# Reworked start-up: input and first weight loads split over two DMA queues, residual and hi/lo input parts taken straight from PSUM, and a reordered first FFN tile

A Trainium2 kernel in raw Bass, reviewed for correctness before it was run.

## The reference

~~~python
import jax, jax.numpy as jnp
from jax import lax
import numpy as np
D_MODEL = 1024
BATCH = 1
SEQ = 256
DEPTH = 2
N_META = 16
N_MIXERS = 2
D_FF = 2816
CONV_WIDTH = 3
GLA_HEADS = 4
GLA_DK = D_MODEL // 2
GLA_DV = D_MODEL
GLA_HEAD_K = GLA_DK // GLA_HEADS
GLA_HEAD_V = GLA_DV // GLA_HEADS
GLA_GATE_RANK = 16
GLA_GATE_NORMALIZER = 16.0
GLA_CHUNK = 64
DEEPNORM_ALPHA = (2.0 * DEPTH) ** 0.25
DEEPNORM_BETA = (8.0 * DEPTH) ** -0.25
LN_EPS = 1e-5
RMS_EPS = 1e-6
N_CONV_LAYERS = (DEPTH + 1) // 2
N_GLA_LAYERS = DEPTH // 2
kernel_name = "hybrid_shortconv_gla_macaron_deepnorm"
def layer_norm(x, gain, bias):
    xf = x.astype(jnp.float32)
    mu = jnp.mean(xf, axis=-1, keepdims=True)
    var = jnp.mean(jnp.square(xf - mu), axis=-1, keepdims=True)
    y = (xf - mu) * lax.rsqrt(var + LN_EPS) * gain.astype(jnp.float32) + bias.astype(jnp.float32)
    return y.astype(x.dtype)
def swiglu_ffn(h, w_in, w_out):
    gate, up = jnp.split(h @ w_in, 2, axis=-1)
    return (jax.nn.silu(gate) * up) @ w_out
def short_conv_mixer(h, w_in, w_conv, w_out):
    bgate, cgate, u = jnp.split(h @ w_in, 3, axis=-1)
    u = cgate * u
    L = u.shape[1]
    up = jnp.pad(u, ((0, 0), (CONV_WIDTH - 1, 0), (0, 0)))
    conv = w_conv[0] * up[:, 0:L]
    for tap in range(1, CONV_WIDTH):
        conv = conv + w_conv[tap] * up[:, tap:tap + L]
    return (bgate * conv) @ w_out
def gla_mixer(h, w_in, w_gate_up, b_gate, norm_w, w_out):
    bsz, L, _ = h.shape
    f32 = jnp.float32
    splits = [GLA_DK, 2 * GLA_DK, 2 * GLA_DK + GLA_DV, 2 * GLA_DK + 2 * GLA_DV]
    q, k, v, g, gz = jnp.split(h @ w_in, splits, axis=-1)
    log_a = jax.nn.log_sigmoid((gz @ w_gate_up + b_gate).astype(f32)) / GLA_GATE_NORMALIZER
    q = q.astype(f32) * (GLA_HEAD_K ** -0.5)
    k = k.astype(f32)
    v = v.astype(f32)
    pad = (-L) % GLA_CHUNK
    padw = ((0, 0), (pad, 0), (0, 0))
    q, k, v, log_a = (jnp.pad(t, padw) for t in (q, k, v, log_a))
    Lp = L + pad
    nc = Lp // GLA_CHUNK
    def to_chunks(t, d):
        return t.reshape(bsz, nc, GLA_CHUNK, GLA_HEADS, d).transpose(1, 0, 3, 2, 4)
    q = to_chunks(q, GLA_HEAD_K)
    k = to_chunks(k, GLA_HEAD_K)
    v = to_chunks(v, GLA_HEAD_V)
    b = jnp.cumsum(to_chunks(log_a, GLA_HEAD_K), axis=3)
    b_ref = b[:, :, :, GLA_CHUNK // 2:GLA_CHUNK // 2 + 1, :]
    b_last = b[:, :, :, -1:, :]
    scores = jnp.einsum('nbhik,nbhjk->nbhij', q * jnp.exp(b - b_ref), k * jnp.exp(b_ref - b))
    causal = jnp.tril(jnp.ones((GLA_CHUNK, GLA_CHUNK), dtype=bool))
    scores = jnp.where(causal, scores, 0.0)
    o_intra = jnp.einsum('nbhij,nbhjv->nbhiv', scores, v)
    q_inter = q * jnp.exp(b)
    k_state = k * jnp.exp(b_last - b)
    decay = jnp.exp(b_last[:, :, :, 0, :])
    def step(state, xs):
        qi, ks, vi, dec = xs
        o = jnp.einsum('bhck,bhkv->bhcv', qi, state)
        state = dec[..., None] * state + jnp.einsum('bhck,bhcv->bhkv', ks, vi)
        return state, o
    s0 = jnp.zeros((bsz, GLA_HEADS, GLA_HEAD_K, GLA_HEAD_V), f32)
    _, o_inter = lax.scan(step, s0, (q_inter, k_state, v, decay))
    o = (o_intra + o_inter).transpose(1, 0, 3, 2, 4).reshape(bsz, Lp, GLA_HEADS, GLA_HEAD_V)[:, pad:]
    o = o * lax.rsqrt(jnp.mean(jnp.square(o), axis=-1, keepdims=True) + RMS_EPS) * norm_w.astype(f32)
    o = o.reshape(bsz, L, GLA_DV).astype(h.dtype) * jax.nn.silu(g)
    return o @ w_out
def setup_inputs(seed: int = 0) -> dict:
    key = jax.random.key(seed)
    ks = jax.random.split(key, 16)
    nrm = jax.random.normal
    D, F = D_MODEL, D_FF
    gla_in_width = 2 * GLA_DK + 2 * GLA_DV + GLA_GATE_RANK
    return {
        "x": nrm(ks[0], (BATCH, SEQ, D), jnp.float32),
        "meta_tokens": nrm(ks[1], (N_META, D), jnp.float32),
        "ln_gain": 1.0 + 0.02 * nrm(ks[2], (DEPTH, 3, D), jnp.float32),
        "ln_bias": 0.02 * nrm(ks[3], (DEPTH, 3, D), jnp.float32),
        "ffn_w_in": nrm(ks[4], (DEPTH, 2, D, 2 * F), jnp.float32) * D ** -0.5,
        "ffn_w_out": nrm(ks[5], (DEPTH, 2, F, D), jnp.float32) * (F ** -0.5 * DEEPNORM_BETA),
        "conv_w_in": nrm(ks[6], (N_CONV_LAYERS, D, 3 * D), jnp.float32) * D ** -0.5,
        "conv_w": nrm(ks[7], (N_CONV_LAYERS, CONV_WIDTH, D), jnp.float32) * CONV_WIDTH ** -0.5,
        "conv_w_out": nrm(ks[8], (N_CONV_LAYERS, D, D), jnp.float32) * (D ** -0.5 * DEEPNORM_BETA),
        "gla_w_in": nrm(ks[9], (N_GLA_LAYERS, D, gla_in_width), jnp.float32) * D ** -0.5,
        "gla_w_gate_up": nrm(ks[10], (N_GLA_LAYERS, GLA_GATE_RANK, GLA_DK), jnp.float32) * GLA_GATE_RANK ** -0.5,
        "gla_b_gate": 0.01 * nrm(ks[11], (N_GLA_LAYERS, GLA_DK), jnp.float32),
        "gla_norm_w": 1.0 + 0.02 * nrm(ks[12], (N_GLA_LAYERS, GLA_HEAD_V), jnp.float32),
        "gla_w_out": nrm(ks[13], (N_GLA_LAYERS, GLA_DV, D), jnp.float32) * (GLA_DV ** -0.5 * DEEPNORM_BETA),
    }
def reference(x, meta_tokens, ln_gain, ln_bias, ffn_w_in, ffn_w_out, conv_w_in, conv_w, conv_w_out,
              gla_w_in, gla_w_gate_up, gla_b_gate, gla_norm_w, gla_w_out):
    bsz = x.shape[0]
    meta = jnp.broadcast_to(meta_tokens[None].astype(x.dtype), (bsz, N_META, D_MODEL))
    h = jnp.concatenate([meta, x], axis=1)
    for i in range(DEPTH):
        h = layer_norm(DEEPNORM_ALPHA * h + 0.5 * swiglu_ffn(h, ffn_w_in[i, 0], ffn_w_out[i, 0]),
                       ln_gain[i, 0], ln_bias[i, 0])
        j = i // N_MIXERS
        if i % N_MIXERS == 0:
            mix = short_conv_mixer(h, conv_w_in[j], conv_w[j], conv_w_out[j])
        else:
            mix = gla_mixer(h, gla_w_in[j], gla_w_gate_up[j], gla_b_gate[j], gla_norm_w[j], gla_w_out[j])
        h = layer_norm(DEEPNORM_ALPHA * h + mix, ln_gain[i, 1], ln_bias[i, 1])
        h = layer_norm(DEEPNORM_ALPHA * h + 0.5 * swiglu_ffn(h, ffn_w_in[i, 1], ffn_w_out[i, 1]),
                       ln_gain[i, 2], ln_bias[i, 2])
    return h[:, N_META:]
_drawn_inputs = setup_inputs
def setup_inputs(seed=0):
    import zlib
    import numpy as np
    out = dict(_drawn_inputs(seed))
    spreads = {}
    factors = {'gla_b_gate': 8.0, 'gla_norm_w': 8.0}
    for name, (base, spread) in spreads.items():
        noise = np.random.default_rng([zlib.crc32(name.encode()), seed]).standard_normal(out[name].shape)
        drawn = base * np.exp(spread * noise) if base else spread * noise
        out[name] = __import__('jax').numpy.asarray(drawn.astype(out[name].dtype))
    for name, factor in factors.items():
        out[name] = (out[name] * factor).astype(out[name].dtype)
    return out
~~~

## The kernel before

This version passed the check below.

Parts that the change does not touch are left out, as marked.

~~~python
from contextlib import ExitStack
import concourse.bass as bass
from concourse import mybir
F32 = mybir.dt.float32
F32R = mybir.dt.float32r
ALU = mybir.AluOpType
ACT = mybir.ActivationFunctionType
P = 128
LN_EPS = 1e-5
RMS_EPS = 1e-6
RAW = 4
RING = 8
KU = 8
FOLD = 4
def hybrid_trunk(nc, x, meta_tokens, ln_gain, ln_bias, ffn_w_in, ffn_w_out, conv_w_in, conv_w,
                 conv_w_out, gla_w_in, gla_w_gate_up, gla_b_gate, gla_norm_w, gla_w_out, out):
    _, SEQ, D = x.shape
    META = meta_tokens.shape[0]
    DEPTH = ln_gain.shape[0]
    F = ffn_w_out.shape[2]
    TAPS = conv_w.shape[1]
    RANK, DK = gla_w_gate_up.shape[1:]
    T = META + SEQ
    KD = D // P
    KF = F // P
    HEADS = DK // P
    VT = KD // HEADS
    HV = VT * P
    CH = 64
    NC = SEQ // CH
    KT0 = META + (NC - 1) * CH
    ALPHA = (2.0 * DEPTH) ** 0.25
    SETS = 3
    PAIRS = 4
    assert D == KU * P and META < CH // 2 and gla_norm_w.shape[1] == HV and DEPTH == 2
    FFN_IN, FFN_OUT = 2 * KF, 3 * KD
    K_PARTS = [(0, 8), (8, 16), (16, KF)]
    GLA_TILES = 1 + KD // 2 + KD // 2 + KD + KD
# ... lines 39 to 43 left out
    UNITS = at
    CONV_PARTS = (1, 2, 0)
    FFN_NORM = [0, 2, 3, 5]
    CONV_NORM, GLA_NORM = 1, 4
    LAST_NORM = 3 * DEPTH - 1
    ctx = ExitStack()
    with ctx:
        def sb(name, shape, dt=F32):
            return ctx.enter_context(nc.sbuf_tensor(name, shape, dt))
        def sem(name):
            return ctx.enter_context(nc.semaphore(name))
# ... lines 55 to 84 left out
        with ExitStack() as inner:
            mid_hi = inner.enter_context(nc.sbuf_tensor("mid_hi", [P, KF, T], F32R))
            mid_lo = inner.enter_context(nc.sbuf_tensor("mid_lo", [P, KF, T], F32R))
        with ExitStack() as first:
            x_tok = first.enter_context(nc.sbuf_tensor("x_tok", [P, SEQ // P, D], F32))
            meta_tok = first.enter_context(nc.sbuf_tensor("meta_tok", [META, D], F32))
            const_rows = first.enter_context(nc.sbuf_tensor("const_rows", [P, P], F32))
        with ExitStack() as final:
            out_tok = final.enter_context(nc.sbuf_tensor("out_tok", [P, SEQ // P, D], F32))
        with ExitStack() as conv:
            cu = conv.enter_context(nc.sbuf_tensor("cu", [P, 2, TAPS - 1 + T], F32))
            u_sb = conv.enter_context(nc.sbuf_tensor("u_sb", [P, 2, T], F32))
            conv_t = conv.enter_context(nc.sbuf_tensor("conv_t", [P, 2, T], F32))
            yc_hi = conv.enter_context(nc.sbuf_tensor("yc_hi", [P, KD, T], F32R))
            yc_lo = conv.enter_context(nc.sbuf_tensor("yc_lo", [P, KD, T], F32R))
        gla = ctx.enter_context(ExitStack())
        def gb(name, shape, dt=F32):
            return gla.enter_context(nc.sbuf_tensor(name, shape, dt))
# ... lines 103 to 108 left out
        BLOCKS = 1 + NC // 2
# ... lines 110 to 121 left out
        with ExitStack() as raw_stage:
            zg_hi = raw_stage.enter_context(nc.sbuf_tensor("zg_hi", [P, KD, T + 2], F32R))
            zg_lo = raw_stage.enter_context(nc.sbuf_tensor("zg_lo", [P, KD, T + 2], F32R))
# ... lines 125 to 130 left out
        y_t = q_pos[:, 0:2, :]
        gzT = sb("gzT", [RANK + 1, T])
        gate_up = sb("gate_up", [RANK + 1, DK])
        cum = sb("cum", [P, P])
        pick = sb("pick", [P, P])
        bank = [ctx.enter_context(nc.psum_tensor(f"bank{i}", [P, 512], F32)) for i in range(8)]
        raw_landed = [sem(f"raw_landed{i}") for i in range(RAW)]
        hi_split, lo_split, unit_used = sem("hi_split"), sem("lo_split"), sem("unit_used")
        rows_landed, gate_landed = sem("rows_landed"), sem("gate_landed")
        meta_landed, x_landed = sem("meta_landed"), [sem("x_landed0"), sem("x_landed1")]
        ident_zeroed, masks_set, fills_done = sem("ident_zeroed"), sem("masks_set"), sem("fills_done")
        consts_turned, consts_ready = sem("consts_turned"), sem("consts_ready")
        x_turned, h0_ready = sem("x_turned"), sem("h0_ready")
        xhi_ready, xlo_ready, resid_ready = sem("xhi_ready"), sem("xlo_ready"), sem("resid_ready")
        zghi_ready, zglo_ready, fold_cols = sem("zghi_ready"), sem("zglo_ready"), sem("fold_cols")
        fold_step, fold_ready, alpha_bias_ready = sem("fold_step"), sem("fold_ready"), sem("alpha_bias_ready")
        silu_ready, prod_ready = sem("silu_ready"), sem("prod_ready")
        midhi_ready, mid_ready = sem("midhi_ready"), sem("mid_ready")
        z_ready, shift_meaned, shift_copied = sem("z_ready"), sem("shift_meaned"), sem("shift_copied")
        shifted, sq_ready, total_ready, totals_ready = sem("shifted"), sem("sq_ready"), sem("total_ready"), sem("totals_ready")
        stat_ready, mean_copied, meansq_ready = sem("stat_ready"), sem("mean_copied"), sem("meansq_ready")
        z_summed, sq_summed = sem("z_summed"), sem("sq_summed")
        mean_filled, z0_rounded = sem("mean_filled"), sem("z0_rounded")
        first_centred = sem("first_centred")
        centred, var_ready, std_ready, rstd_ready = sem("centred"), sem("var_ready"), sem("std_ready"), sem("rstd_ready")
# ... lines 156 to 171 left out
        RMS_BANKS = (6, 7, 4, 5)
        Y_CHUNKS = {21: (0, 1), 22: (2, 3), 23: (4, 5), 24: (6, 7)}
# ... lines 174 to 190 left out
            return slice(0, META) if c == 0 else slice((c - 1) % 2 * CH, ((c - 1) % 2 + 1) * CH)
        def outer_tile(c):
            i, first = [(6, 0), (6, HV), (4, 0), (7, 0)][c]
            return bank[i][:, first:first + HV]
        def body(c):
            return slice((c - 1) * CH, c * CH)
        block = ctx.enter_context(nc.Block())
        @block.sync
        def _(sp):
            def load(n, source):
                if n >= RAW:
                    sp.wait_ge(lo_split, n + 1 - RAW)
                elif n in (1, 2):
                    sp.wait_ge(x_landed[n - 1], 16)
                cols = source.shape[-1]
                dst = raw[:, n % RAW, :].rearrange("p (k c) -> p k c", c=P)[:, 0:source.shape[1], 0:cols]
                sp.dma_start(dst, source).then_inc(raw_landed[n % RAW], 16)
            def columns(w):
                return w.rearrange("(k p) n -> p k n", p=P)
            def load_ffn(f, n0):
                w_in = columns(ffn_w_in[f // 2, f % 2])
                w_out = columns(ffn_w_out[f // 2, f % 2])
                for t in range(KF):
                    load(n0 + 2 * t, w_in[:, :, t * P:(t + 1) * P])
                    load(n0 + 2 * t + 1, w_in[:, :, F + t * P:F + (t + 1) * P])
                for j in range(KD):
                    for u, (k0, k1) in enumerate(K_PARTS):
                        load(n0 + FFN_IN + 3 * j + u, w_out[:, k0:k1, j * P:(j + 1) * P])
            sp.dma_start(x_tok[:, :, 0:D // 2], x[0].rearrange("(b p) d -> p b d", p=P)[:, :, 0:D // 2]).then_inc(x_landed[0], 16)
            load_ffn(0, unit0["f0"])
            n = unit0["conv"]
            w = columns(conv_w_in[0])
            for m in range(KD):
                for u, part in enumerate(CONV_PARTS):
                    load(n + 3 * m + u, w[:, :, part * D + m * P:part * D + (m + 1) * P])
            w = columns(conv_w_out[0])
            for m in range(KD):
                load(n + 3 * KD + m, w[:, :, m * P:(m + 1) * P])
            load_ffn(1, unit0["f1"])
            load_ffn(2, unit0["f2"])
            n = unit0["gla"]
# ... lines 232 to 240 left out
            for part in range(3):
                sp.wait_ge(out_copied, part + 1)
                b, cols = part % 2, slice(part // 2 * D // 2, (part // 2 + 1) * D // 2)
                sp.dma_start(out[0, b * P:(b + 1) * P, cols], out_tok[:, b, cols]).then_inc(out_stored, 16)
            sp.wait_ge(out_stored, 16 * 4)
        @block.gpsimd
        def _(pool):
# ... lines 248 to 258 left out
            for n in range(2):
                pool.wait_ge(hi_split, n + 1)
                if n:
                    pool.wait_ge(lo_split, n)
                nc.gpsimd.tensor_tensor(w_lo[:, n, :], raw[:, n, :], w_hi[:, n, :].bitcast(F32),
                                        ALU.subtract).then_inc(lo_split, 1)
# ... lines 265 to 308 left out
            def apply_decays(h):
                pool.wait_ge(exps_ready, 5 * h + 1)
                pool.wait_ge(gla_evac, 1 + HEADS)
                if h >= 2:
                    pool.wait_ge(k_turned, h - 1)
                nc.gpsimd.tensor_tensor(k_st[:, h % 2, :], kT[:, h, 0:KT0], e_last[:], ALU.mult).then_inc(kst_ready, 1)
                pool.wait_ge(exps_ready, 5 * h + 4)
                pool.wait_ge(gla_evac, 1 + 2 * HEADS)
                nc.gpsimd.tensor_tensor(q_pos[:, h, :], qT[:, h, :], e_buf[:, 0, :], ALU.mult).then_inc(decayed, 1)
                pool.wait_ge(kst_ready, h + 1)
                nc.gpsimd.tensor_tensor(kT[:, h, META:T], kT[:, h, META:T], e_buf[:, 1, :], ALU.mult)
                pool.wait_ge(decayed, 2 * h + 1)
                nc.gpsimd.tensor_tensor(qT[:, h, :], qT[:, h, :], e_buf[:, 2, :], ALU.mult).then_inc(decayed, 1)
            def mask_scores(h):
                if h:
# ... lines 324 to 330 left out
            def gate_output(m):
                pool.wait_ge(gla_evac, 2 + 2 * HEADS + KD + m)
                pool.wait_ge(o_scaled, m + 1)
                if m >= 2:
                    pool.wait_ge(y_ready, m - 1)
                nc.gpsimd.tensor_tensor(y_t[:, m % 2, :], o_sb[:, m, :], silu_out[:, m, :], ALU.mult).then_inc(y_step, 1)
            for h in range(HEADS):
                apply_decays(h)
                mask_scores(h)
            for m in range(KD):
                gate_output(m)
            add_up(GLA_NORM, SEQ)
            centre(GLA_NORM, SEQ)
            add_up(LAST_NORM, SEQ)
            centre(LAST_NORM, SEQ)
        @block.scalar
        def _(act):
            def split_hi(n):
                if n >= RING:
                    act.wait_ge(unit_used, n + 1 - RING)
                act.wait_ge(raw_landed[n % RAW], (n // RAW + 1) * 16)
                nc.scalar.activation(w_hi[:, n % RING, :], raw[:, n % RAW, :], ACT.Copy).then_inc(hi_split, 1)
            def square_chunk(q, mo, n_tok):
                cols = tokens(n_tok)
                if mo == 0:
                    act.wait_ge(shifted, q + 1)
                    nc.scalar.activation(total_sq[:, cols], resid[:, 0, cols], ACT.Square).then_inc(sq_ready, 1)
                    return
                act.wait_ge(z_ready, KD * q + mo + 1)
                if mo >= 2:
                    act.wait_ge(totals_ready, (KD - 2) * q + mo - 1)
                elif q:
                    act.wait_ge(stat_ready, 2 * q)
                nc.scalar.activation(sq[:, mo % 2, cols], resid[:, slice(mo, mo + 1), cols],
# ... lines 365 to 370 left out
            def take_residual(q, k, n_tok):
                cols = tokens(n_tok)
                act.wait_ge(xlo_ready, KD * (q + 1) + k + 1)
                nc.scalar.activation(resid[:, k, cols], resid[:, k, cols], ACT.Identity, scale=ALPHA,
                                     bias=alpha_bias[:, q * KD + k:q * KD + k + 1]).then_inc(resid_ready, 1)
            def normalise(q, n_tok, late=None, early=None):
                cols = tokens(n_tok)
                act.wait_ge(stat_ready, 2 * q + 1)
                nc.scalar.activation(mean_sq[:, cols], bank[4][:, 0:n_tok], ACT.Square).then_inc(meansq_ready, 1)
                nc.scalar.activation(mean[:, cols], bank[4][:, 0:n_tok], ACT.Copy).then_inc(mean_copied, 1)
                act.wait_ge(var_ready, q + 1)
                nc.scalar.activation(std[:, cols], var[:, cols], ACT.Sqrt, bias=eps[:, 0:1]).then_inc(std_ready, 1)
                if late is not None:
                    split_hi(late + RING)
                for k in range(KD):
# ... lines 386 to 390 left out
                    nc.scalar.activation(x_hi[:, k, cols], resid[:, k, cols], ACT.Identity,
                                         bias=ln_bias_col(q, k)).then_inc(xhi_ready, 1)
                    if k == 2 and early is not None:
                        early()
# ... lines 395 to 404 left out
            def out_projection(q, n0, parts, n_tok, early=None):
# ... lines 406 to 434 left out
                for mo in range(KD):
                    chunk(mo)
            def ffn(f, n0, n_tok, q, early=None):
                cols = tokens(n_tok)
                def silu(t):
                    g = KF * f + t
                    if q is not None and 2 * t < FOLD:
# ... lines 442 to 444 left out
                        return
                    act.wait_ge(unit_used, n0 + 2 * t + 1)
                    if g >= SETS:
                        act.wait_ge(mid_ready, g - SETS + 1)
                    nc.scalar.activation(silu_g[:, t % SETS, cols], bank[2 * (t % PAIRS)][:, 0:n_tok],
                                         ACT.Silu).then_inc(silu_ready, 1)
                def tile(t):
                    n = n0 + 2 * t
                    split_hi(n + RING)
# ... lines 454 to 459 left out
                    for u in range(1, 4):
                        split_hi(n0 + u + RING)
                else:
                    split_hi(n0 + RING)
                    silu(0)
                    split_hi(n0 + 1 + RING)
                    split_hi(n0 + 2 + RING)
                    silu(1)
                    split_hi(n0 + 3 + RING)
                for t in range(2, KF):
                    tile(t)
                out_projection(FFN_NORM[f], n0 + FFN_IN, 3, n_tok, early)
            act.dma_start(meta_tok[:], meta_tokens).then_inc(meta_landed, 16)
            act.dma_start(x_tok[:, :, D // 2:], x[0].rearrange("(b p) d -> p b d", p=P)[:, :, D // 2:]).then_inc(x_landed[1], 16)
            split_hi(0)
            for k in range(KD):
                act.wait_ge(h0_ready, k + 1)
                nc.scalar.activation(x_hi[:, k, :], resid[:, k, :], ACT.Copy).then_inc(xhi_ready, 1)
                if k == 3:
                    split_hi(1)
            for n in range(2, RING):
                split_hi(n)
            act.wait_ge(consts_turned, 1)
            nc.scalar.activation(consts[:], bank[5][:, 0:consts.shape[1]], ACT.Copy).then_inc(consts_ready, 1)
            act.wait_ge(xlo_ready, KD)
            nc.scalar.mul(resid[:], resid[:], ALPHA).then_inc(alpha_applied, 1)
            act.wait_ge(consts_ready, 1)
            nc.scalar.mul(alpha_bias[:], consts[:, 6 * KD:12 * KD], ALPHA).then_inc(alpha_bias_ready, 1)
            act.wait_ge(fills_done, 1)
            act.wait_ge(alpha_bias_ready, 1)
            ffn(0, unit0["f0"], T, None)
            n0 = unit0["conv"]
            def copy_u(m):
                if m == 0:
                    act.wait_ge(fold_ready, FOLD * FFN_NORM[0] + 2)
                    nc.scalar.activation(u_sb[:, 0, :], unfolded[:, 1, :], ACT.Identity,
                                         bias=fold_bias[:, 1:2]).then_inc(u_copied, 1)
                    return
                act.wait_ge(unit_used, n0 + 3 * m + 2)
                if m >= 2:
                    act.wait_ge(conv_step, 6 * (m - 2) + 1)
                nc.scalar.activation(u_sb[:, m % 2, :], bank[(3 * m + 1) % 8][:, 0:T], ACT.Copy).then_inc(u_copied, 1)
            def conv_chunk(m):
                n = n0 + 3 * m
# ... lines 504 to 518 left out
            def gla_tile(j):
                if j < FOLD:
# ... lines 521 to 525 left out
                    return
                act.wait_ge(unit_used, n0 + j + 1)
                ps = bank[7 if j == FOLD else (j - 5) % 2]
                if j <= HEADS:
# ... lines 530 to 623 left out
        def _(dve):
            def split_lo(n):
                dve.wait_ge(hi_split, n + 1)
                s = n % RING
                nc.vector.tensor_tensor(w_lo[:, s, :], raw[:, n % RAW, :], w_hi[:, s, :].bitcast(F32),
                                        ALU.subtract).then_inc(lo_split, 1)
            def take_shift(q, mo, n_tok):
                r = resid[:, slice(mo, mo + 1), tokens(n_tok)]
                nc.vector.tensor_tensor(r, r, shift[:, tokens(n_tok)], ALU.subtract).then_inc(shift_off, 1)
            def z_chunk(q, mo, n_tok):
                cols = tokens(n_tok)
                scale = 0.5 if q in FFN_NORM else 1.0
                z = resid[:, slice(mo, mo + 1), cols]
                if mo == 0:
                    if q == 0:
                        dve.wait_ge(alpha_applied, 1)
                    else:
                        dve.wait_ge(resid_ready, KD * q)
                if mo == 1:
                    dve.wait_ge(shift_meaned, q + 1)
                    nc.vector.tensor_copy(shift[:, cols], bank[4][:, 0:n_tok]).then_inc(shift_copied, 1)
                    dve.wait_ge(shift_copied, q + 1)
                    nc.vector.tensor_tensor(resid[:, 0:1, cols], resid[:, 0:1, cols], shift[:, cols],
                                            ALU.subtract).then_inc(shifted, 1)
                    take_shift(q, 1, n_tok)
                if mo >= 1:
                    dve.wait_ge(shift_off, (KD - 1) * q + mo)
                nc.vector.scalar_tensor_tensor(out=z, in0=bank[6 + mo % 2][:, 0:n_tok], scalar=scale, in1=z,
                                               op0=ALU.mult, op1=ALU.add).then_inc(z_ready, 1)
                if 1 <= mo < KD - 1:
                    take_shift(q, mo + 1, n_tok)
# ... lines 655 to 663 left out
            def raw_low(q, mo, n_tok):
# ... lines 665 to 667 left out
                nc.vector.scalar_tensor_tensor(out=zg_lo[:, at, cols], in0=resid[:, at, cols],
                                               scalar=gain_at(q, mo), in1=zg_hi[:, at, cols].bitcast(F32),
                                               op0=ALU.mult, op1=ALU.subtract).then_inc(zglo_ready, 1)
            def unfold(q, n0, u, n_tok):
                cols = tokens(n_tok)
                ps = bank[u]
                dve.wait_ge(unit_used, n0 + u + 1)
                nc.vector.scalar_tensor_tensor(out=unfolded[:, u, cols], in0=mean[:, cols], scalar=ps[:, n_tok:n_tok + 1],
                                               in1=ps[:, 0:n_tok], op0=ALU.mult, op1=ALU.subtract,
                                               reverse1=True).then_inc(fold_step, 1)
                nc.vector.tensor_copy(fold_bias[:, u:u + 1], ps[:, n_tok + 1:n_tok + 2])
                dve.wait_ge(fold_step, FOLD * q + u + 1)
                nc.vector.tensor_tensor(unfolded[:, u, cols], unfolded[:, u, cols], rstd[:, cols],
                                        ALU.mult).then_inc(fold_ready, 1)
            def normalise(q, n_tok, late=None, early=None):
                cols = tokens(n_tok)
                dve.wait_ge(z_ready, KD * (q + 1))
# ... lines 685 to 763 left out
            def ffn(f, n0, n_tok, q, early=None):
                cols = tokens(n_tok)
                def gate_times_up(t):
# ... lines 767 to 769 left out
                    if q is not None and 2 * t < FOLD:
                        dve.wait_ge(fold_ready, FOLD * q + 2 * t + 2)
                        nc.vector.scalar_tensor_tensor(out=prod[:, s, cols], in0=unfolded[:, 2 * t + 1, cols],
                                                       scalar=fold_bias[:, 2 * t + 1:2 * t + 2], in1=silu_g[:, s, cols],
                                                       op0=ALU.add, op1=ALU.mult).then_inc(prod_ready, 1)
                    else:
                        dve.wait_ge(unit_used, n0 + 2 * t + 2)
                        nc.vector.tensor_tensor(prod[:, s, cols], bank[2 * (t % PAIRS) + 1][:, 0:n_tok], silu_g[:, s, cols],
                                                ALU.mult).then_inc(prod_ready, 1)
                    dve.wait_ge(prod_ready, g + 1)
                    at_t = slice(t, t + 1)
                    nc.vector.tensor_copy(mid_hi[:, at_t, cols], prod[:, s:s + 1, cols]).then_inc(midhi_ready, 1)
                    dve.wait_ge(midhi_ready, g + 1)
                    nc.vector.tensor_tensor(mid_lo[:, at_t, cols], prod[:, s:s + 1, cols],
                                            mid_hi[:, at_t, cols].bitcast(F32), ALU.subtract).then_inc(mid_ready, 1)
                def tile(t):
                    n = n0 + 2 * t
                    split_lo(n + RING)
# ... lines 788 to 805 left out
                    split_lo(n0 + 3 + RING)
                for t in range(2, KF):
                    tile(t)
                out_projection(FFN_NORM[f], n0 + FFN_IN, 3, n_tok, early)
            nc.vector.memset(meanD[:], 1.0 / D)
            nc.vector.memset(meanV[:], 1.0 / HV)
            nc.vector.memset(rstd[:, 0:P], 1.0 / P).then_inc(mean_filled, 1)
            dve.wait_ge(mean_filled, 1)
            nc.vector.tensor_copy(mean128[:], rstd[:, 0:P])
            nc.vector.memset(eps[:, 0:1], LN_EPS)
            nc.vector.memset(gzT[:], 1.0).then_inc(gz_ones, 1)
            nc.vector.memset(eps[:, 1:2], RMS_EPS).then_inc(fills_done, 1)
            def take_x(k):
                dve.wait_ge(x_turned, k + 1)
                nc.vector.tensor_copy(resid[:, k, :], bank[k][:, 0:T]).then_inc(h0_ready, 1)
            def first_x_low(k):
                dve.wait_ge(xhi_ready, k + 1)
                nc.vector.tensor_tensor(x_lo[:, k, :], resid[:, k, :], x_hi[:, k, :].bitcast(F32),
                                        ALU.subtract).then_inc(xlo_ready, 1)
            for k in range(4):
                take_x(k)
            for k in range(4):
                first_x_low(k)
                take_x(k + 4)
            for k in range(4, KD):
                first_x_low(k)
            dve.wait_ge(lo_split, 2)
            for n in range(2, RING):
                split_lo(n)
            dve.wait_ge(consts_ready, 1)
            ffn(0, unit0["f0"], T, None)
            n0 = unit0["conv"]
            nc.vector.memset(cu[:, :, 0:TAPS - 1], 0.0).then_inc(pad_zeroed, 1)
            dve.wait_ge(pad_zeroed, 1)
            def convolve(m):
                s = m % 2
                done = 6 * m
                dve.wait_ge(u_copied, m + 1)
# ... lines 844 to 847 left out
                if m == 0:
                    nc.vector.scalar_tensor_tensor(out=cu[:, s, TAPS - 1:TAPS - 1 + T], in0=unfolded[:, 0, :],
                                                   scalar=fold_bias[:, 0:1], in1=u_sb[:, s, :], op0=ALU.add,
                                                   op1=ALU.mult).then_inc(conv_step, 1)
                elif m == 1:
                    nc.vector.scalar_tensor_tensor(out=cu[:, s, TAPS - 1:TAPS - 1 + T], in0=unfolded[:, 3, :],
                                                   scalar=fold_bias[:, 3:4], in1=u_sb[:, s, :], op0=ALU.add,
                                                   op1=ALU.mult).then_inc(conv_step, 1)
                else:
                    nc.vector.tensor_tensor(cu[:, s, TAPS - 1:TAPS - 1 + T], c_ps, u_sb[:, s, :],
                                            ALU.mult).then_inc(conv_step, 1)
                dve.wait_ge(conv_step, done + 1)
                nc.vector.tensor_scalar(t0, cu[:, s:s + 1, 0:T], conv_col(0, mm), None, ALU.mult).then_inc(conv_step, 1)
                dve.wait_ge(conv_step, done + 2)
                nc.vector.scalar_tensor_tensor(out=t1, in0=cu[:, s:s + 1, 1:1 + T], scalar=conv_col(1, mm), in1=t0,
                                               op0=ALU.mult, op1=ALU.add).then_inc(conv_step, 1)
                dve.wait_ge(conv_step, done + 3)
                nc.vector.scalar_tensor_tensor(out=t0, in0=cu[:, s:s + 1, 2:2 + T], scalar=conv_col(2, mm), in1=t1,
                                               op0=ALU.mult, op1=ALU.add).then_inc(conv_step, 1)
                split_lo(n0 + 3 * m + 1 + RING)
                dve.wait_ge(conv_step, done + 4)
                if m == 0:
                    nc.vector.scalar_tensor_tensor(out=conv_t[:, 1, :], in0=unfolded[:, 2, :], scalar=fold_bias[:, 2:3],
                                                   in1=conv_t[:, 0, :], op0=ALU.add, op1=ALU.mult).then_inc(conv_step, 1)
                else:
                    dve.wait_ge(unit_used, n0 + 3 * m + 3)
                    nc.vector.tensor_tensor(t1, b_ps, t0, ALU.mult).then_inc(conv_step, 1)
                dve.wait_ge(conv_step, done + 5)
                nc.vector.tensor_copy(yc_hi[:, at_m, :], t1).then_inc(conv_step, 1)
# ... lines 877 to 994 left out
        def _(pe):
            def block_of(w, n, k):
                return w[:, n % RING, k * P:(k + 1) * P]
            def multiply(ps, n, source, cols, k0=0, k1=KU, first=True, last=True, ready=None):
                hi, lo = source
                pe.wait_ge(lo_split, n + 1)
                for k in range(k0, k1):
                    if ready is not None:
                        pe.wait_ge(ready[0], ready[1] + k + 1)
                    w_h, w_l = block_of(w_hi, n, k - k0), block_of(w_lo, n, k - k0)
                    nc.tensor.matmul(ps, w_h, hi[:, k, cols], start=first and k == k0, stop=False)
                    nc.tensor.matmul(ps, w_h, lo[:, k, cols], start=False, stop=False)
                    mm = nc.tensor.matmul(ps, w_l, hi[:, k, cols], start=False, stop=last and k == k1 - 1)
                mm.then_inc(unit_used, 1)
            def mean_total(q, n_tok):
                pe.wait_ge(z_summed, q + 1)
                nc.tensor.matmul(bank[4][:, 0:n_tok], meanD[:], total[:, tokens(n_tok)], start=True,
                                 stop=True).then_inc(stat_ready, 1)
            def mean_squares(q, n_tok):
                pe.wait_ge(sq_summed, q + 1)
                nc.tensor.matmul(bank[5][:, 0:n_tok], meanD[:], total_sq[:, tokens(n_tok)], start=True,
                                 stop=True).then_inc(stat_ready, 1)
            def multiply_raw(n0, q, n_tok):
                cols = slice(T - n_tok, T + 2)
                def part(u, k0, k1):
# ... lines 1020 to 1026 left out
                    if k1 == KD:
                        mm.then_inc(unit_used, 1)
                pe.wait_ge(lo_split, n0 + 1)
                pe.wait_ge(fold_cols, 4 * (q + 1))
                part(0, 0, 5)
                mean_total(q, n_tok)
                mean_squares(q, n_tok)
                part(0, 5, KD - 1)
                pe.wait_ge(lo_split, n0 + 2)
                part(1, 0, KD - 1)
                part(0, KD - 1, KD)
                part(1, KD - 1, KD)
                for u in range(2, FOLD):
                    pe.wait_ge(lo_split, n0 + u + 1)
                    part(u, 0, KD)
                pe.wait_ge(mean_copied, q + 1)
                pe.wait_ge(var_ready, q + 1)
            def keep_warm(n, count, free=bank[6]):
                for _ in range(count):
                    nc.tensor.matmul(free[:], block_of(w_hi, n, 0), w_hi[:, n % RING, 0:512], start=True, stop=True)
            def out_projection(q, n0, k_parts, source, ready, n_tok):
                shift_in = 0 if source[0].shape[2] == T else T - n_tok
                src_cols = slice(tokens(n_tok).start - shift_in, T - shift_in)
                cols = tokens(n_tok)
                parts = len(k_parts)
                def mean_of_first():
                    pe.wait_ge(z0_rounded, q + 1)
                    nc.tensor.matmul(bank[4][:, 0:n_tok], mean128[:], z0_hi[:, cols], start=True,
                                     stop=True).then_inc(shift_meaned, 1)
                def chunk(mo):
                    ps = bank[6 + mo % 2][:, 0:n_tok]
                    if mo >= 2:
# ... lines 1059 to 1069 left out
                    mean_total(q, n_tok)
                    mean_squares(q, n_tok)
            def ffn(f, n0, n_tok, q):
                cols = tokens(n_tok)
                def tile(t, ready=None):
                    g = KF * f + t
                    if t >= PAIRS:
                        pe.wait_ge(mid_ready, g - PAIRS + 1)
                    for half in range(2):
                        multiply(bank[2 * (t % PAIRS) + half][:, 0:n_tok], n0 + 2 * t + half, (x_hi, x_lo), cols,
                                 ready=ready if half == 0 else None)
                if q is None:
                    tile(0, ready=(xlo_ready, 0))
                    turn_constants()
                    tile(1)
                else:
                    multiply_raw(n0, q, n_tok)
                if q is None:
                    pe.wait_ge(consts_ready, 1)
                tile(2, ready=None if q is None else (xlo_ready, KD * (q + 1)))
                for t in range(3, KF):
                    tile(t)
                pe.wait_ge(mid_ready, KF * f + KF - 2)
                out_projection(FFN_NORM[f], n0 + FFN_IN, K_PARTS, (mid_hi, mid_lo), (mid_ready, KF * f), n_tok)
            def turn_constants():
                n_rows = consts.shape[1]
                pe.wait_ge(rows_landed, 16 * 4)
                pe.wait_ge(xlo_ready, KD)
                nc.tensor.transpose(bank[5][:, 0:n_rows], const_rows[0:n_rows, :],
                                    ident[0:n_rows, 0:n_rows]).then_inc(consts_turned, 1)
            pe.wait_ge(masks_set, 1)
            pe.wait_ge(meta_landed, 16)
            for k in range(KD):
                if k == KD // 2:
                    pe.wait_ge(hi_split, 1)
                    keep_warm(0, 2, bank[KD - 1])
                if k % (KD // 2) == 0:
                    pe.wait_ge(x_landed[k // (KD // 2)], 16)
                chunk_cols = slice(k * P, (k + 1) * P)
                nc.tensor.transpose(bank[k][:, 0:META], meta_tok[:, chunk_cols], ident[0:META, 0:META])
                for b in range(SEQ // P):
                    mm = nc.tensor.transpose(bank[k][:, META + b * P:META + (b + 1) * P], x_tok[:, b, chunk_cols], ident[:])
                mm.then_inc(x_turned, 1)
            pe.wait_ge(fills_done, 1)
            ffn(0, unit0["f0"], T, None)
            n0 = unit0["conv"]
            every = slice(0, T)
            multiply_raw(n0, FFN_NORM[0], T)
            def conv_chunk(m):
                for part in range(1 if m == 1 else 0, 3):
                    unit = 3 * m + part
                    if unit >= 8:
                        pe.wait_ge(conv_step, 6 * ((unit - 8) // 3) + (5 if (unit - 8) % 3 == 2 else 1))
                    multiply(bank[unit % 8][:, 0:T], n0 + unit, (x_hi, x_lo), every,
                             ready=(xlo_ready, KD * (FFN_NORM[0] + 1)) if m == 1 and part == 1 else None)
            for m in range(1, KD):
# ... lines 1126 to 1132 left out
            def logits():
                pe.wait_ge(gla_evac, 1)
                pe.wait_ge(gate_landed, 32)
                for b in range(BLOCKS):
                    r = slice(0, META) if b == 0 else slice(META + (b - 1) * P, META + b * P)
                    nc.tensor.matmul(bank[4 + b][0:r.stop - r.start, :], gzT[:, r], gate_up[:], start=True,
                                     stop=True).then_inc(logits_made, 1)
            def cumulate(h):
                pe.wait_ge(log_a_ready, 2)
# ... lines 1142 to 1144 left out
                for b in range(BLOCKS):
                    r = slice(0, META) if b == 0 else slice(META + (b - 1) * P, META + b * P)
                    size = r.stop - r.start
                    mm = nc.tensor.matmul(bank[6 + h % 2][:, r], log_a[0:size, b, h * P:(h + 1) * P],
                                          cum[0:size, 0:size], start=True, stop=True)
                mm.then_inc(cum_made, 1)
            def turn_v(v):
                pe.wait_ge(gla_evac, 2 + 2 * HEADS + v)
# ... lines 1153 to 1255 left out
_INS = ["x", "meta_tokens", "ln_gain", "ln_bias", "ffn_w_in", "ffn_w_out", "conv_w_in", "conv_w", "conv_w_out",
        "gla_w_in", "gla_w_gate_up", "gla_b_gate", "gla_norm_w", "gla_w_out"]
_OUTS = [((1, 256, 1024), "float32")]
def kernel(**inputs):
# ... lines 1260 to 1265 left out
    for name in _INS:
        a = _np.ascontiguousarray(inputs[name])
        arrays[f"in_{name}_dram"] = a
        args.append(nc.dram_tensor(f"in_{name}_dram", a.shape, _mybir.dt.from_np(a.dtype), kind="ExternalInput").ap())
    for i, (shape, dtype) in enumerate(_OUTS):
        dt = _mybir.dt.from_np(_np.dtype(dtype))
        args.append(nc.dram_tensor(f"out_{i}_dram", shape, dt, kind="ExternalOutput").ap())
# ... lines 1273 to 1277 left out
~~~

## The change

The change shortens the time before the first FFN matmul. The token loads and the first weight unit are split between the SP and Activation queues. ScalarE rounds the transposed input straight from PSUM while VectorE forms the low part and the first two scaled residual chunks, and ScalarE scales the other six. TensorE is warmed with dummy matmuls on a constant, and the first weight unit does its high-weight products before its low weights are needed.

~~~diff
--- before.py
+++ after.py
@@ -139,9 +139,9 @@
         rows_landed, gate_landed = sem("rows_landed"), sem("gate_landed")
         meta_landed, x_landed = sem("meta_landed"), [sem("x_landed0"), sem("x_landed1")]
         ident_zeroed, masks_set, fills_done = sem("ident_zeroed"), sem("masks_set"), sem("fills_done")
         consts_turned, consts_ready = sem("consts_turned"), sem("consts_ready")
-        x_turned, h0_ready = sem("x_turned"), sem("h0_ready")
+        x_turned, first_resid, first_landed = sem("x_turned"), sem("first_resid"), sem("first_landed")
         xhi_ready, xlo_ready, resid_ready = sem("xhi_ready"), sem("xlo_ready"), sem("resid_ready")
         zghi_ready, zglo_ready, fold_cols = sem("zghi_ready"), sem("zglo_ready"), sem("fold_cols")
         fold_step, fold_ready, alpha_bias_ready = sem("fold_step"), sem("fold_ready"), sem("alpha_bias_ready")
         silu_ready, prod_ready = sem("silu_ready"), sem("prod_ready")
@@ -199,10 +199,8 @@
         def _(sp):
             def load(n, source):
                 if n >= RAW:
                     sp.wait_ge(lo_split, n + 1 - RAW)
-                elif n in (1, 2):
-                    sp.wait_ge(x_landed[n - 1], 16)
                 cols = source.shape[-1]
                 dst = raw[:, n % RAW, :].rearrange("p (k c) -> p k c", c=P)[:, 0:source.shape[1], 0:cols]
                 sp.dma_start(dst, source).then_inc(raw_landed[n % RAW], 16)
             def columns(w):
@@ -210,14 +208,18 @@
             def load_ffn(f, n0):
                 w_in = columns(ffn_w_in[f // 2, f % 2])
                 w_out = columns(ffn_w_out[f // 2, f % 2])
                 for t in range(KF):
-                    load(n0 + 2 * t, w_in[:, :, t * P:(t + 1) * P])
+                    if n0 + t > 0:
+                        load(n0 + 2 * t, w_in[:, :, t * P:(t + 1) * P])
                     load(n0 + 2 * t + 1, w_in[:, :, F + t * P:F + (t + 1) * P])
                 for j in range(KD):
                     for u, (k0, k1) in enumerate(K_PARTS):
                         load(n0 + FFN_IN + 3 * j + u, w_out[:, k0:k1, j * P:(j + 1) * P])
-            sp.dma_start(x_tok[:, :, 0:D // 2], x[0].rearrange("(b p) d -> p b d", p=P)[:, :, 0:D // 2]).then_inc(x_landed[0], 16)
+            first_unit = columns(ffn_w_in[0, 0])[:, :, 0:P]
+            sp.dma_start(x_tok[:, 0, 0:D // 2], x[0, 0:P, 0:D // 2]).then_inc(x_landed[0], 16)
+            sp.dma_start(raw[:, 0, 0:D // 2].rearrange("p (k c) -> p k c", c=P), first_unit[:, 0:KD // 2, :]).then_inc(raw_landed[0], 16)
+            sp.dma_start(x_tok[:, 0, D // 2:], x[0, 0:P, D // 2:]).then_inc(x_landed[1], 16)
             load_ffn(0, unit0["f0"])
             n = unit0["conv"]
             w = columns(conv_w_in[0])
             for m in range(KD):
@@ -348,8 +350,10 @@
             def split_hi(n):
                 if n >= RING:
                     act.wait_ge(unit_used, n + 1 - RING)
                 act.wait_ge(raw_landed[n % RAW], (n // RAW + 1) * 16)
+                if n == 0:
+                    act.wait_ge(first_landed, 16)
                 nc.scalar.activation(w_hi[:, n % RING, :], raw[:, n % RAW, :], ACT.Copy).then_inc(hi_split, 1)
             def square_chunk(q, mo, n_tok):
                 cols = tokens(n_tok)
                 if mo == 0:
@@ -468,22 +472,32 @@
                     split_hi(n0 + 3 + RING)
                 for t in range(2, KF):
                     tile(t)
                 out_projection(FFN_NORM[f], n0 + FFN_IN, 3, n_tok, early)
+            act.dma_start(x_tok[:, 1, 0:D // 2], x[0, P:, 0:D // 2]).then_inc(x_landed[0], 16)
             act.dma_start(meta_tok[:], meta_tokens).then_inc(meta_landed, 16)
-            act.dma_start(x_tok[:, :, D // 2:], x[0].rearrange("(b p) d -> p b d", p=P)[:, :, D // 2:]).then_inc(x_landed[1], 16)
+            act.dma_start(raw[:, 0, D // 2:].rearrange("p (k c) -> p k c", c=P),
+                          ffn_w_in[0, 0].rearrange("(k p) n -> p k n", p=P)[:, KD // 2:, 0:P]).then_inc(first_landed, 16)
+            act.dma_start(x_tok[:, 1, D // 2:], x[0, P:, D // 2:]).then_inc(x_landed[1], 16)
+            def round_x(k):
+                act.wait_ge(x_turned, k + 1)
+                nc.scalar.activation(x_hi[:, k, :], bank[k][:, 0:T], ACT.Copy).then_inc(xhi_ready, 1)
+            def scale_x(k):
+                nc.scalar.mul(resid[:, k, :], bank[k][:, 0:T], ALPHA).then_inc(alpha_applied, 1)
+            for k in range(4):
+                round_x(k)
             split_hi(0)
-            for k in range(KD):
-                act.wait_ge(h0_ready, k + 1)
-                nc.scalar.activation(x_hi[:, k, :], resid[:, k, :], ACT.Copy).then_inc(xhi_ready, 1)
-                if k == 3:
-                    split_hi(1)
-            for n in range(2, RING):
+            for k in range(4, KD):
+                round_x(k)
+            split_hi(1)
+            for k in range(2, KD):
+                scale_x(k)
+                if k % 2:
+                    split_hi(2 + k // 2 - 1)
+            for n in range(5, RING):
                 split_hi(n)
             act.wait_ge(consts_turned, 1)
             nc.scalar.activation(consts[:], bank[5][:, 0:consts.shape[1]], ACT.Copy).then_inc(consts_ready, 1)
-            act.wait_ge(xlo_ready, KD)
-            nc.scalar.mul(resid[:], resid[:], ALPHA).then_inc(alpha_applied, 1)
             act.wait_ge(consts_ready, 1)
             nc.scalar.mul(alpha_bias[:], consts[:, 6 * KD:12 * KD], ALPHA).then_inc(alpha_bias_ready, 1)
             act.wait_ge(fills_done, 1)
             act.wait_ge(alpha_bias_ready, 1)
@@ -635,9 +649,10 @@
                 scale = 0.5 if q in FFN_NORM else 1.0
                 z = resid[:, slice(mo, mo + 1), cols]
                 if mo == 0:
                     if q == 0:
-                        dve.wait_ge(alpha_applied, 1)
+                        dve.wait_ge(first_resid, 2)
+                        dve.wait_ge(alpha_applied, KD - 2)
                     else:
                         dve.wait_ge(resid_ready, KD * q)
                 if mo == 1:
                     dve.wait_ge(shift_meaned, q + 1)
@@ -814,22 +829,15 @@
             nc.vector.tensor_copy(mean128[:], rstd[:, 0:P])
             nc.vector.memset(eps[:, 0:1], LN_EPS)
             nc.vector.memset(gzT[:], 1.0).then_inc(gz_ones, 1)
             nc.vector.memset(eps[:, 1:2], RMS_EPS).then_inc(fills_done, 1)
-            def take_x(k):
+            for k in range(KD):
                 dve.wait_ge(x_turned, k + 1)
-                nc.vector.tensor_copy(resid[:, k, :], bank[k][:, 0:T]).then_inc(h0_ready, 1)
-            def first_x_low(k):
+                if k < 2:
+                    nc.vector.tensor_scalar(resid[:, k, :], bank[k][:, 0:T], ALPHA, None, ALU.mult).then_inc(first_resid, 1)
                 dve.wait_ge(xhi_ready, k + 1)
-                nc.vector.tensor_tensor(x_lo[:, k, :], resid[:, k, :], x_hi[:, k, :].bitcast(F32),
+                nc.vector.tensor_tensor(x_lo[:, k, :], bank[k][:, 0:T], x_hi[:, k, :].bitcast(F32),
                                         ALU.subtract).then_inc(xlo_ready, 1)
-            for k in range(4):
-                take_x(k)
-            for k in range(4):
-                first_x_low(k)
-                take_x(k + 4)
-            for k in range(4, KD):
-                first_x_low(k)
             dve.wait_ge(lo_split, 2)
             for n in range(2, RING):
                 split_lo(n)
             dve.wait_ge(consts_ready, 1)
@@ -1040,11 +1048,8 @@
                     pe.wait_ge(lo_split, n0 + u + 1)
                     part(u, 0, KD)
                 pe.wait_ge(mean_copied, q + 1)
                 pe.wait_ge(var_ready, q + 1)
-            def keep_warm(n, count, free=bank[6]):
-                for _ in range(count):
-                    nc.tensor.matmul(free[:], block_of(w_hi, n, 0), w_hi[:, n % RING, 0:512], start=True, stop=True)
             def out_projection(q, n0, k_parts, source, ready, n_tok):
                 shift_in = 0 if source[0].shape[2] == T else T - n_tok
                 src_cols = slice(tokens(n_tok).start - shift_in, T - shift_in)
                 cols = tokens(n_tok)
@@ -1078,40 +1083,60 @@
                     for half in range(2):
                         multiply(bank[2 * (t % PAIRS) + half][:, 0:n_tok], n0 + 2 * t + half, (x_hi, x_lo), cols,
                                  ready=ready if half == 0 else None)
                 if q is None:
-                    tile(0, ready=(xlo_ready, 0))
+                    first_multiply(n0)
+                    pe.wait_ge(first_resid, 2)
+                    multiply(bank[1][:, 0:T], n0 + 1, (x_hi, x_lo), cols)
                     turn_constants()
+                    pe.wait_ge(alpha_applied, 2)
                     tile(1)
                 else:
                     multiply_raw(n0, q, n_tok)
                 if q is None:
                     pe.wait_ge(consts_ready, 1)
+                    pe.wait_ge(alpha_applied, KD - 2)
                 tile(2, ready=None if q is None else (xlo_ready, KD * (q + 1)))
                 for t in range(3, KF):
                     tile(t)
                 pe.wait_ge(mid_ready, KF * f + KF - 2)
                 out_projection(FFN_NORM[f], n0 + FFN_IN, K_PARTS, (mid_hi, mid_lo), (mid_ready, KF * f), n_tok)
+            def first_multiply(n):
+                pe.wait_ge(hi_split, n + 1)
+                pe.wait_ge(first_resid, 1)
+                ps = bank[0][:, 0:T]
+                for k in range(KD):
+                    pe.wait_ge(xlo_ready, k + 1)
+                    nc.tensor.matmul(ps, block_of(w_hi, n, k), x_hi[:, k, :], start=k == 0, stop=False)
+                    nc.tensor.matmul(ps, block_of(w_hi, n, k), x_lo[:, k, :], start=False, stop=False)
+                pe.wait_ge(lo_split, n + 1)
+                for k in range(KD):
+                    mm = nc.tensor.matmul(ps, block_of(w_lo, n, k), x_hi[:, k, :], start=False, stop=k == KD - 1)
+                mm.then_inc(unit_used, 1)
+            def warm_up(count):
+                for _ in range(count):
+                    nc.tensor.matmul(bank[KD - 1][:, 0:P], mean128[:], mean128[:], start=True, stop=True)
             def turn_constants():
                 n_rows = consts.shape[1]
                 pe.wait_ge(rows_landed, 16 * 4)
                 pe.wait_ge(xlo_ready, KD)
+                pe.wait_ge(alpha_applied, 4)
                 nc.tensor.transpose(bank[5][:, 0:n_rows], const_rows[0:n_rows, :],
                                     ident[0:n_rows, 0:n_rows]).then_inc(consts_turned, 1)
+            pe.wait_ge(fills_done, 1)
+            warm_up(20)
             pe.wait_ge(masks_set, 1)
             pe.wait_ge(meta_landed, 16)
             for k in range(KD):
-                if k == KD // 2:
-                    pe.wait_ge(hi_split, 1)
-                    keep_warm(0, 2, bank[KD - 1])
                 if k % (KD // 2) == 0:
-                    pe.wait_ge(x_landed[k // (KD // 2)], 16)
+                    if k:
+                        warm_up(4)
+                    pe.wait_ge(x_landed[k // (KD // 2)], 32)
                 chunk_cols = slice(k * P, (k + 1) * P)
                 nc.tensor.transpose(bank[k][:, 0:META], meta_tok[:, chunk_cols], ident[0:META, 0:META])
                 for b in range(SEQ // P):
                     mm = nc.tensor.transpose(bank[k][:, META + b * P:META + (b + 1) * P], x_tok[:, b, chunk_cols], ident[:])
                 mm.then_inc(x_turned, 1)
-            pe.wait_ge(fills_done, 1)
             ffn(0, unit0["f0"], T, None)
             n0 = unit0["conv"]
             every = slice(0, T)
             multiply_raw(n0, FFN_NORM[0], T)
~~~

## The check

The check is the build for the chip, then a run in the instruction-level simulator with its race detector on. The run must end, and the outputs must be finite and agree with the reference within bounds. The ways it can end:

A. it passes
B. a data race: two accesses to the same memory (SBUF, PSUM or DRAM) that nothing orders, a PSUM bank conflict among them
C. a semaphore race: a wait that different increments can meet, or an increment or clear that is not ordered with a wait and can change what the wait sees
D. deadlock or hang: instructions wait on each other for ever, whether the build finds the cycle, the simulator stops, or the run times out
E. NaN or inf turns up in an output or on the way
F. wrong values: finite, but they differ from the reference by more than the check allows
G. a read of memory that was never written or still holds another tile's data, or an access out of bounds
H. the build refuses the kernel: no space, an operand or instruction that the hardware rules do not allow, or a check of the builder such as low-precision accumulation
I. the chip stops the program with an error

## The review, before the run

**Input tokens.** `x_landed[0]` and `x_landed[1]` each receive two DMAs, one from SP and one from Activation, 32 in all. PE waits `x_landed[k // (KD // 2)], 32`, so no partial fill can meet the wait. Transposes k = 0..3 read columns 0:512 of both blocks and k = 4..7 read the rest, which matches the four transfers. The removed SP waits on `x_landed` only paced the weight loads, since `raw` and `x_tok` are separate buffers.

**First weight unit.** Half goes to `raw_landed[0]` and half to `first_landed`; `split_hi(0)` waits for 16 on each. `if n0 + t > 0` skips only `load(0)`. `load(4)` refills slot 0 after `lo_split` ≥ 1, which follows `hi_split` ≥ 1 and therefore both halves. `split_hi(4)` then needs `raw_landed[0]` = 32, which is the true count.

**ScalarE order.** The order is `round_x` 0..3, `split_hi(0)`, `round_x` 4..7, `split_hi(1)`. Then `scale_x` 2..7 runs with splits 2, 3, 4 after k = 3, 5, 7, followed by splits 5..7. Each unit is split exactly once and in order. Splits 2 and 3 need only unconditional loads. Split 4 needs `lo_split` 1 and split 5 needs 2, both from GpSimd. Splits 6 and 7 need `lo_split` 3 and 4 from VectorE, whose loop needs only `x_turned` and `xhi_ready`. No cycle appears.

**PSUM reuse by PE.**
- Bank 0: `first_multiply` waits `first_resid` 1 and `xlo_ready` 1. The second implies `xhi_ready` 1, so all three readers are done.
- Bank 1: `first_resid` 2 is waited, and `xlo_ready` 8 is already seen.
- Bank 5: `alpha_applied` 4 means `scale_x(5)` is done, because k = 2 gives count 1.
- Banks 2 and 3: `alpha_applied` 2 is enough.
- Banks 4, 6 and 7: `alpha_applied, KD - 2` is 6, the last scale. `consts_ready` also protects bank 5.
- Bank 7: the warm-up matmuls precede its transposes on the same in-order engine, and nothing reads it until `x_turned` 8.

**Accumulation.** Bank 0 has `start` only at the first k = 0 product and `stop` at the last `w_lo` product, with no other group in that bank between. `unit_used` still becomes 1 and then 2, so SiLU, the gate product and `split_hi(8)` see the old counts. The increment follows every read of `w_hi[0]` and `w_lo[0]`.

**Residual.** VectorE writes chunks 0 and 1, ScalarE writes 2..7. `z_chunk` waits for `first_resid` 2 and `alpha_applied` 6 before any update. `x_lo` no longer reads `resid`, so early scaling cannot corrupt it. Later counts of `xhi_ready` and `xlo_ready` still start from 8.

**Warm-up operand.** `mean128` is written before the memset that increments `fills_done`, on the same engine. `fold_bias` already relies on the same form of ordering. PE waits `fills_done` before `warm_up(20)`, so no unwritten bytes are read.

**Aliased memory.** `x_tok`, `meta_tok` and `const_rows` appear to share space with `mid_hi`. VectorE has passed `x_turned` 8 and `consts_ready` before its first write there.

**Operands and numerics.** Each VectorE instruction has one PSUM tensor input. The hi/lo values are the same as before; only the order of some fp32 additions changes.

**Least trust.** ScalarE and VectorE now read one bank with no order between the two reads. For k < 2, `round_x(k)` and the `tensor_scalar` both start at `x_turned` k + 1. `scale_x(k)` and the `x_lo` subtraction for one k are also unordered. The Trainium skill's PSUM page says two engines reading one bank and quadrant together also collide on silicon. No write is in the pair, so an ordinary race check has no hazard to report; a bank check that counts read against read would flag it. A smaller doubt is a leftover use of `keep_warm`, or of the old `x_landed` or `alpha_applied` counts, in lines not shown.

Chances: A 75%, B 14%, C 2%, D 2%, E 1%, F 2%, G 1%, H 2%, I 1%.

Forecast: A

## The result

The version failed with a data race.

~~~text
PsumBankConflict: PSUM bank conflict (core 0): Activation READ(bank0) and the earlier DVE READ(bank0) both use PSUM bank 0, partitions 0-31, and nothing orders them: the earlier instruction is DVE instruction #8 and engine Activation is only synchronized with DVE instructions through #7. Two engines may not access one 2048-byte PSUM bank within the same 32-partition quadrant at the same time, reads included and whether or not their bytes overlap (here partitions 0-127 on DVE and 0-127 on Activation): the bank is one single-ported RAM per partition and the hardware does not arbitrate. On trn2 the NEFF runs to completion and NRT reports TRAINIUM_NC_ERROR_TYPE_PSUM_COLLISION (NRT_EXEC_COMPLETED_WITH_ERR, code 1004), a colliding read can return corrupted data and a colliding Activation or DVE write is mostly dropped; measured for every pairing of a PE write, an Activation read or write and a DVE read or write in one block, clean across quadrants and across banks. Order the two with a semaphore wait, or put them on different banks. (neuron-cc's scheduler fences such pairs, in a pass concourse does not run; Tile serializes the accesses to each PSUM bank.)
Prior Instruction I-3063 : DVE TensorScalarPtr wait:S[x_turned]>=1 out=[dt.float32@resid_set:[[2176, 128], [1, 272]]] in=[dt.float32@bank0_set:[[512, 128], [1, 272]], 1.4142135623730951] op0=AluOpType.mult reverse0=False op1=AluOpType.bypass reverse1=False apply_transpose=False is_tensor_scalar_addr=False is_scalar_tensor_tensor=False is_tensor_tensor_scan=False negate_second_output=False  update:S[first_resid]++1
Current Instruction I-1169 : ACT Activation wait:S[x_turned]>=1 out=[dt.float32r@x_hi_set:[[2176, 128], [1, 272]]] in=[dt.float32@bank0_set:[[512, 128], [1, 272]], 0, 1, 0] func=ActivationFunctionType.Copy  update:S[xhi_ready]++1
~~~

## The repair

A later version passed the same check. Against the failing version:

~~~diff
--- before.py
+++ after.py
@@ -476,18 +476,19 @@
             act.dma_start(x_tok[:, 1, 0:D // 2], x[0, P:, 0:D // 2]).then_inc(x_landed[0], 16)
             act.dma_start(meta_tok[:], meta_tokens).then_inc(meta_landed, 16)
             act.dma_start(raw[:, 0, D // 2:].rearrange("p (k c) -> p k c", c=P),
                           ffn_w_in[0, 0].rearrange("(k p) n -> p k n", p=P)[:, KD // 2:, 0:P]).then_inc(first_landed, 16)
             act.dma_start(x_tok[:, 1, D // 2:], x[0, P:, D // 2:]).then_inc(x_landed[1], 16)
             def round_x(k):
                 act.wait_ge(x_turned, k + 1)
                 nc.scalar.activation(x_hi[:, k, :], bank[k][:, 0:T], ACT.Copy).then_inc(xhi_ready, 1)
             def scale_x(k):
+                act.wait_ge(xlo_ready, k + 1)
                 nc.scalar.mul(resid[:, k, :], bank[k][:, 0:T], ALPHA).then_inc(alpha_applied, 1)
             for k in range(4):
                 round_x(k)
             split_hi(0)
             for k in range(4, KD):
                 round_x(k)
             split_hi(1)
             for k in range(2, KD):
                 scale_x(k)
@@ -825,22 +826,21 @@
             nc.vector.memset(meanD[:], 1.0 / D)
             nc.vector.memset(meanV[:], 1.0 / HV)
             nc.vector.memset(rstd[:, 0:P], 1.0 / P).then_inc(mean_filled, 1)
             dve.wait_ge(mean_filled, 1)
             nc.vector.tensor_copy(mean128[:], rstd[:, 0:P])
             nc.vector.memset(eps[:, 0:1], LN_EPS)
             nc.vector.memset(gzT[:], 1.0).then_inc(gz_ones, 1)
             nc.vector.memset(eps[:, 1:2], RMS_EPS).then_inc(fills_done, 1)
             for k in range(KD):
-                dve.wait_ge(x_turned, k + 1)
+                dve.wait_ge(xhi_ready, k + 1)
                 if k < 2:
                     nc.vector.tensor_scalar(resid[:, k, :], bank[k][:, 0:T], ALPHA, None, ALU.mult).then_inc(first_resid, 1)
-                dve.wait_ge(xhi_ready, k + 1)
                 nc.vector.tensor_tensor(x_lo[:, k, :], bank[k][:, 0:T], x_hi[:, k, :].bitcast(F32),
                                         ALU.subtract).then_inc(xlo_ready, 1)
             dve.wait_ge(lo_split, 2)
             for n in range(2, RING):
                 split_lo(n)
             dve.wait_ge(consts_ready, 1)
             ffn(0, unit0["f0"], T, None)
             n0 = unit0["conv"]
             nc.vector.memset(cu[:, :, 0:TAPS - 1], 0.0).then_inc(pad_zeroed, 1)
~~~

## Which parts matter

Each of these was run through the same check:

- only the part of the repair at lines 485 to 485 (from `nc.scalar.mul(resid[:, k, :], bank[k][:, 0:T], ALPHA).then_inc(alpha_a`) of the failing version: failed with a data race, as before
- only the part of the repair at lines 834 to 837 (from `dve.wait_ge(x_turned, k + 1)`) of the failing version: failed with a data race, as before

## Why

The fault is a pair of reads of one PSUM bank on two engines with no order between them. Before the change, bank k had one reader after the transposes: VectorE's `nc.vector.tensor_copy(resid[:, k, :], bank[k][:, 0:T])`. ScalarE then read `resid` in SBUF. The change makes both engines read the bank directly.

The reported pair is at k = 0. On ScalarE, `round_x(0)` runs `act.wait_ge(x_turned, k + 1)` and then reads `bank[0]` into `x_hi`. On VectorE, the loop runs `dve.wait_ge(x_turned, k + 1)` and then the `tensor_scalar` that reads `bank[0]` into `resid`. The message shows the same `wait:S[x_turned]>=1` on both, with `update:S[xhi_ready]++1` on one and `update:S[first_resid]++1` on the other. One PE increment releases both. The VectorE wait on `xhi_ready` comes only after the `tensor_scalar`, too late to order it.

The number #8 agrees with the code. VectorE first issues seven instructions: `meanD`, `meanV`, `rstd`, the `mean128` copy, `eps[:, 0:1]`, `gzT` and `eps[:, 1:2]`. The eighth is the k = 0 `tensor_scalar`. ScalarE is synchronised through #7 because that memset increments `fills_done`, PE waits for it before `warm_up(20)`, and PE's transposes then raise `x_turned`. The pair at k = 1 has the same form.

A second family exists for k = 2..7. `scale_x(k)` reads `bank[k]` on ScalarE with no wait of its own. VectorE's `x_lo` subtraction reads the same bank after `xhi_ready` k + 1. That wait places the subtraction after `round_x(k)`, but nothing places `scale_x(k)` before or after it.

The repair has two parts.

- `dve.wait_ge(xhi_ready, k + 1)` moves ahead of the `tensor_scalar`, so `round_x(k)` has finished its read before VectorE starts either of its own. The dropped `x_turned` wait is implied, since `round_x(k)` waited for it.
- `act.wait_ge(xlo_ready, k + 1)` in `scale_x` puts ScalarE's second read after VectorE's subtraction.

Each part alone failed with a data race, so both are needed and neither is incidental. The messages of those two runs are not shown. By the code, the first part alone leaves the `scale_x` pairs and the second alone leaves the `round_x` pairs.

The repair is a cure: the added wait and the moved wait order the reads by completion. They add no cycle, because every `round_x` precedes every `scale_x` on ScalarE, and VectorE's subtraction needs only `xhi_ready`. The complete version passed.

The evidence does not show how much start-up time the waits give back, or whether the reads would overlap in time on a chip.

## On a chip

The fault can do harm on a chip if the two reads overlap, which is likely at k = 0 because one semaphore increment releases both, and depends on timing for the other pairs; this kernel was not run on one. The Trainium skill's PSUM page reports that ScalarE and VectorE reads of one bank and quadrant raised `PSUM_COLLISION` on 20 of 20 executes of its test, with status 1004 and mostly wrong data in the colliding reads, so `x_hi`, `x_lo` or `resid` could be corrupted.

## The review in hindsight

The review found the cause and chose another letter. Its "Least trust" paragraph names both families: `round_x(k)` against the `tensor_scalar` for k < 2, and `scale_x(k)` against the `x_lo` subtraction. It even cites the page saying that such reads collide on silicon.

The step that went wrong is "No write is in the pair, so an ordinary race check has no hazard to report". That weighed the check as if it worked by read and write hazards, although the same sentence goes on to allow for a bank check that would flag the pair. The description of a data race included "a PSUM bank conflict among them", and a bank conflict on this chip counts reads against reads. Having shown that no line ordered the pair, the review had no code that closed the suspicion, yet gave it 14%.

The section "PSUM reuse by PE" carefully ordered PE's later writes after all readers, but did not compare the readers with one another. The "Least trust" paragraph did make that comparison, with two engines both starting at `x_turned` k + 1; only whether the check counts reads against reads was left, and the wording of the data-race ending answers that.

The other findings on queues, counts and accumulation were not contradicted by the run, and the repair left those parts alone.

## What to carry to other kernels

When a change lets a second engine read PSUM directly instead of an SBUF copy, list every access of each bank by engine and find the semaphore that orders each cross-engine pair, reads against reads included. Being released by the same producer semaphore does not order two engines with each other. Check each read separately: here each half of the repair alone still failed, because by the code one half orders the pairs on banks 0 and 1, which VectorE reads twice, and the other the pairs on banks 2 to 7, which ScalarE reads twice.
